# A change to a kernel

A Trainium2 kernel in raw Bass. Each change is traced through the code before it is run; then its result is given, and at the end why.

## The inputs

From the reference program:

~~~python
D_MODEL = 1024
BATCH = 1
SEQ = 256
DEPTH = 2
CHUNK = 64
N_META = 16
Q_BLOCK = 128
EPS = 1e-6
ROPE_THETA = 10000.0
RET_HEADS = 4
RET_QK_DIM = 128
RET_V_DIM = 128
RET_QK_W = RET_HEADS * RET_QK_DIM
RET_WIDTH = RET_HEADS * RET_V_DIM
MLA_HEADS = 4
MLA_NOPE = 128
MLA_ROPE = 64
MLA_V = 128
MLA_Q_RANK = 256
MLA_KV_RANK = 128
MLA_WIDTH = MLA_HEADS * MLA_V
MIX_WIDTH = RET_WIDTH + MLA_WIDTH
IN_SIZES = (RET_QK_W, RET_QK_W, RET_WIDTH, RET_WIDTH, MLA_Q_RANK, MLA_KV_RANK, MLA_ROPE)
D_IN = sum(IN_SIZES)
IN_SPLITS = tuple(int(s) for s in np.cumsum(IN_SIZES)[:-1])
D_FF = 3584
N_EXPERTS = 8
TOP_K = 2
N_DENSE = (DEPTH + 1) // 2
N_MOE = DEPTH // 2
kernel_name = "hybrid_retention_mla_moe_chunk_causal"
_drawn_inputs = setup_inputs
def setup_inputs(seed: int = 0) -> dict:
    key = jax.random.key(seed)
    ks = jax.random.split(key, 24)
    f32 = jnp.float32
    def nrm(k, shape, fan_in):
        return jax.random.normal(k, shape, f32) * (fan_in ** -0.5)
    def gain(k, shape):
        return 1.0 + 0.02 * jax.random.normal(k, shape, f32)
    return {
        "x": jax.random.normal(ks[0], (BATCH, SEQ, D_MODEL), f32),
        "meta_tokens": jax.random.normal(ks[1], (N_META, D_MODEL), f32),
        "attn_norm": gain(ks[2], (DEPTH, D_MODEL)),
        "w_in": nrm(ks[3], (DEPTH, D_MODEL, D_IN), D_MODEL),
        "q_norm": gain(ks[4], (DEPTH, MLA_Q_RANK)),
        "w_uq": nrm(ks[5], (DEPTH, MLA_Q_RANK, MLA_HEADS * (MLA_NOPE + MLA_ROPE)), MLA_Q_RANK),
        "kv_norm": gain(ks[6], (DEPTH, MLA_KV_RANK)),
        "w_ukv": nrm(ks[7], (DEPTH, MLA_KV_RANK, MLA_HEADS * (MLA_NOPE + MLA_V)), MLA_KV_RANK),
        "ret_out_gain": gain(ks[8], (DEPTH, RET_WIDTH)),
        "mla_out_gain": gain(ks[9], (DEPTH, MLA_WIDTH)),
        "w_out": nrm(ks[10], (DEPTH, MIX_WIDTH, D_MODEL), MIX_WIDTH),
        "ffn_norm": gain(ks[11], (DEPTH, D_MODEL)),
        "dense_w_gate": nrm(ks[12], (N_DENSE, D_MODEL, D_FF), D_MODEL),
        "dense_w_up": nrm(ks[13], (N_DENSE, D_MODEL, D_FF), D_MODEL),
        "dense_w_down": nrm(ks[14], (N_DENSE, D_FF, D_MODEL), D_FF),
        "router_w": nrm(ks[15], (N_MOE, D_MODEL, N_EXPERTS), D_MODEL),
        "moe_w_gate": nrm(ks[16], (N_MOE, N_EXPERTS, D_MODEL, D_FF), D_MODEL),
        "moe_w_up": nrm(ks[17], (N_MOE, N_EXPERTS, D_MODEL, D_FF), D_MODEL),
        "moe_w_down": nrm(ks[18], (N_MOE, N_EXPERTS, D_FF, D_MODEL), D_FF),
        "final_norm": gain(ks[19], (D_MODEL,)),
    }
def setup_inputs(seed=0):
    import zlib
    import numpy as np
    out = dict(_drawn_inputs(seed))
    spreads = {}
    factors = {'ret_out_gain': 4.641, 'final_norm': 8.163, 'q_norm': 3.572, 'ffn_norm': 3.396}
    for name, (base, spread) in spreads.items():
        noise = np.random.default_rng([zlib.crc32(name.encode()), seed]).standard_normal(out[name].shape)
        drawn = base * np.exp(spread * noise) if base else spread * noise
        out[name] = __import__('jax').numpy.asarray(drawn.astype(out[name].dtype))
    for name, factor in factors.items():
        out[name] = (out[name] * factor).astype(out[name].dtype)
    return out
~~~

## The kernel

This version passes the check below. Parts that the changes do not touch are left out, as marked.

~~~python
from contextlib import ExitStack
import numpy as np
import concourse.bass as bass
from concourse import mybir
F32 = mybir.dt.float32
F32R = mybir.dt.float32r
I32 = mybir.dt.int32
ALU = mybir.AluOpType
ACT = mybir.ActivationFunctionType
AX = mybir.AxisListType
P = 128
D = 1024
DK = D // P
META = 16
FRAMES = 256
L = META + FRAMES
CHUNK = 64
EPS = 1e-6
HEADS = 4
# ... lines 20 to 26 left out
TILES_OF = CAP // TOK
# ... lines 28 to 30 left out
GAIN_AT = 10144
# ... lines 32 to 49 left out
ROUNDS = -(-FRAMES // CAP)
PASSES = ROUNDS * EXPERTS
SLOT_COLS = PASSES + 1
# ... lines 53 to 60 left out
C_ROW = C_LOW + EXPERTS * EXPERTS
C_QUARTER = C_ROW + HEADS * P
C_COLS = C_QUARTER + 1
# ... lines 64 to 90 left out
def moe_cols(key):
    return 8 * FQ if key[0] == "w" else D * min(2, FF_TILES - 2 * key[2])
# ... lines 93 to 103 left out
def build(nc, stream, h0, gains, router_w, fnorm, consts, out):
    with ExitStack() as ctx:
        def sb(name, shape, dt=F32):
            return ctx.enter_context(nc.sbuf_tensor(name, shape, dt))
# ... lines 108 to 110 left out
        ring = sb("ring", [P, SLOTS, UNIT])
        w_hi = sb("w_hi", [P, HSLOTS, UNIT], F32R)
        w_lo = sb("w_lo", [P, HSLOTS, UNIT], F32R)
        moe_ring = nc.alloc_sbuf_tensor_at("moe_ring", [P, SLOTS + 2 * HSLOTS, UNIT], F32, offset=ring_at)
        hT = sb("hT", [P, DK, L])
        sq = sb("sq", [P, 8 * L])
        sq3 = sq[:, :].rearrange("p (k t) -> p k t", k=8)
        scratch = sb("scratch", [P, SCRATCH])
        parts_at = -(-nc.sbuf_base // 32) * 32
        parts = sb("parts", [P, 24 * L], F32R)
        parts_ring = nc.alloc_sbuf_tensor_at("parts_ring", [P, 24 * L], F32, offset=parts_at)
        half_a, half_b, half_c = [
            [parts[:, a:a + 4 * L].rearrange("p (k t) -> p k t", k=4) for a in (at, at + 4 * L)] for at in (0, 8 * L, 16 * L)]
        ad = parts[:, 16 * L:24 * L].rearrange("p (b f t) -> p b f t", b=4, f=2)
        ad_hi, ad_lo = [ad[:, 0], ad[:, 1]], [ad[:, 2], ad[:, 3]]
        rows_in_halves = [(half_b, half_c), (half_b, half_a), (half_b, half_a)]
        mla_parts, ret_parts = [half_a, half_c], [half_c, half_a]
        g_sb = sb("g_sb", [P, G_COLS])
        c_sb = sb("c_sb", [P, C_COLS])
        rw_sb = sb("rw_sb", [P, DK, EXPERTS])
        rw_gain = sb("rw_gain", [P, DK, EXPERTS])
        ones = sb("ones", [P, P])[:, :]
        warm = sb("warm", [P, 1])
        eps_sb = sb("eps_sb", [P, 1])
        nmx = sb("nmx", [P, HEADS, 3])
        sums = sb("sums", [P, HEADS, 3])
        rounds_sb = sb("rounds_sb", [P, 2], I32)
        r_row = sb("r_row", [P, L])
        cos_r, sin_r = sb("cos_r", [P, L]), sb("sin_r", [P, L])
        slot_sb = sb("slot_sb", [P, TILES_OF, SLOT_COLS, 3], I32)
        slot_gate = sb("slot_gate", [P, SLOT_COLS, TILES_OF])
        slot_norm = sb("slot_norm", [P, SLOT_COLS, TILES_OF])
# ... lines 143 to 148 stand in the diff
        norm_now = sb("norm_now", [P, TILES_OF])
# ... lines 150 to 156 stand in the diff
            a = scratch[:, at[0]:at[0] + n]
            at[0] += n
            assert at[0] <= SCRATCH, at[0]
            return a
        def carve3(a, b):
            return carve(a * b).rearrange("p (a b) -> p a b", a=a)
        qT, kT, rg = carve3(HEADS, L), carve3(HEADS, L), carve3(HEADS, L)
        qn, kn = carve3(HEADS, L), carve3(HEADS, L)
        rv, vm = carve3(3, 512), carve3(3, 512)
        qpe, kpe, ckv, cq = carve3(2, L), carve(L), carve(L), carve3(2, L)
        raw = carve3(3, L)
        turned = rg[:, 0:3, :]
        rot = carve(L)
        std = carve3(HEADS, L)
        STx, STy = carve3(2, DECAY), carve3(2, L)
        at[0] = 0
        a_dense, sil_dense = carve3(2, L), carve3(2, L)
        at[0] = 0
        acc = carve3(2, D)
        sil_moe = carve3(TILES_OF, FQ)
        ye = carve3(TILES_OF, 256)
        G = carve3(2, CAP)
        graded = carve(512)
        route = carve3(EXPERTS, 2)
# ... lines 181 to 188 left out
        res = carve3(2, D)
# ... lines 190 to 196 left out
        gain_row = scratch[:, GAIN_AT:GAIN_AT + D]
        x_rows = scratch[:, GAIN_AT + D:GAIN_AT + D + TILES_OF * 256].rearrange("p (s c) -> p s c", s=TILES_OF)
        slot_up2 = scratch[:, GAIN_AT + 2 * D - 4:GAIN_AT + 2 * D].rearrange("p (t i) -> p t i", t=2)
        res_quarters = ht_flat[:, TILES_OF * FQ:TILES_OF * FQ + 2 * D].rearrange("p (t d) -> p t d", t=2)
        back = scratch[:, GAIN_AT:GAIN_AT + 2 * D].rearrange("p (t d) -> p t d", t=2)
        res_flat = res[:, :, :].rearrange("p t d -> p (t d)")
        into_tokens = res_flat[:, 0:TILES_OF * FRAMES].rearrange("p (s n) -> p s n", s=TILES_OF)
        y_last = res_flat[:, TILES_OF * FRAMES:TILES_OF * (FRAMES + 256)].rearrange("p (s n) -> p s n", s=TILES_OF)
        place = scratch[:, GAIN_AT + 2 * D:GAIN_AT + 2 * D + 2 * EXPERTS].rearrange("p (t e) -> p t e", t=2)
        placed = scratch[:, GAIN_AT + 2 * D + 16:GAIN_AT + 2 * D + 32].rearrange("p (t e) -> p t e", t=2)
        slot_f = scratch[:, GAIN_AT + 2 * D + 32:GAIN_AT + 2 * D + 36].rearrange("p (t i) -> p t i", t=2)
        slot_up = scratch[:, GAIN_AT + 2 * D + 36:GAIN_AT + 2 * D + 40].rearrange("p (t i) -> p t i", t=2)
        fn_sb = scratch[:, GAIN_AT + 2 * D + 40:GAIN_AT + 3 * D + 40]
# ... lines 210 to 243 left out
        table_set, table_out, table_link, pair_set, slot_out, table_in = (
            sem("table_set"), sem("table_out"), sem("table_link"), sem("pair_set"), sem("slot_out"), sem("table_in"))
        ranked, gates_in = sem("ranked"), sem("gates_in")
        gates_ready, hn_out, rows_in, rows_set = sem("gates_ready"), sem("hn_out"), sem("rows_in"), sem("rows_set")
        acc_out, acc_in, back_zero, back_added = sem("acc_out"), sem("acc_in"), sem("back_zero"), sem("back_added")
# ... lines 249 to 253 left out
        def col(c, n=P):
            return c_sb[:, c:c + n]
        ident, tri = col(C_ID), col(C_TRI)
# ... lines 257 to 295 left out
        def _(sp):
# ... lines 297 to 316 left out
            def load_expert(it, e):
                for m, key in enumerate(MOE_ORDER):
# ... lines 319 to 336 left out
                    sp.wait_ge(w_used, it * EXPERT_UNITS + (MOE_SPLIT + m - MOE_SLOTS + 1))
# ... lines 338 to 342 left out
            load_expert(0, 0)
            sp.wait_ge(order_ready, 1)
            load_others(0)
            sp.wait_ge(rounds_ready, 1)
            rounds = sp.value_load(rounds_sb[0:1, 0:1], min_val=1, max_val=ROUNDS)
            with sp.If(rounds > 1):
                with sp.Fori(1, rounds) as r:
                    load_expert(r * EXPERTS, 0)
                    load_others(r)
            with sp.Else():
                sp.nop()
            sp.wait_ge(res_ready, 1)
            sp.dma_start(out[0:P, :], res[:, 0, :]).then_inc(out_stored, 16)
            sp.wait_ge(res_ready, 2)
            sp.dma_start(out[P:2 * P, 0:512], res[:, 1, 0:512]).then_inc(out_stored, 16)
            sp.wait_ge(out_stored, 48)
        @block.gpsimd
        def _(pool):
            nc.gpsimd.memset(ones, 1.0).then_inc(ones_set, 1)
            nc.gpsimd.memset(eps_sb[:], EPS).then_inc(ones_set, 1)
            nc.gpsimd.memset(nmx[:], 0.0).then_inc(ones_set, 1)
            nc.gpsimd.memset(sums[:], 1.0).then_inc(ones_set, 1)
            nc.gpsimd.memset(STy[:, :, :], 0.0).then_inc(meta_zero, 1)
            pool.wait_ge(gains_in, 16)
# ... lines 367 to 376 stand in the diff
            pool.wait_ge(const_in, 16)
# ... lines 378 to 384 stand in the diff
            pool.dma_start(fn_sb, fnorm[:, 0, :]).then_inc(fn_in, 16)
            table_step = [0]
            def step(ins):
                table_step[0] += 1
                ins.then_inc(table_link, 1)
                pool.wait_ge(table_link, table_step[0])
            def pick(dst, tmp, hot, values):
                step(nc.gpsimd.tensor_tensor(tmp, hot, values, ALU.mult))
                step(nc.gpsimd.tensor_tensor(tmp[:, :, 0:4], tmp[:, :, 0:4], tmp[:, :, 4:8], ALU.add))
                step(nc.gpsimd.tensor_tensor(tmp[:, :, 0:2], tmp[:, :, 0:2], tmp[:, :, 2:4], ALU.add))
                step(nc.gpsimd.tensor_tensor(dst, tmp[:, :, 0:1], tmp[:, :, 1:2], ALU.add))
            pool.wait_ge(ranked, 1)
            pick(v12[:, :, 0:1], gate, oh1, logit)
            pick(v12[:, :, 1:2], gate, oh2, logit)
            step(nc.gpsimd.tensor_tensor(v12[:, :, 2:3], v12[:, :, 1:2], v12[:, :, 0:1], ALU.subtract))
            pool.wait_ge(g_ready, 1)
            nc.gpsimd.tensor_tensor(v12[:, :, 2:3], v12[:, :, 2:3], dev_tok[:, :, 3:4], ALU.mult).then_inc(gexp_in, 1)
            pool.wait_ge(gained_ready, 4)
            for t in range(2):
                nc.gpsimd.tensor_copy(res_quarters[:, t, :].rearrange("p (q b c) -> p b q c", q=4, b=DK),
                                      res[:, t, :].rearrange("p (b q c) -> p b q c", b=DK, q=4)).then_inc(rows_set, 1)
            pool.wait_ge(rows_set, 3)
            pool.dma_start(hn_rows.rearrange("(t p) d -> p t d", t=2), res_quarters[:, :, :]).then_inc(hn_out, 16)
            step(nc.gpsimd.tensor_scalar(place, route[:, 0:EXPERTS, 0:2].rearrange("p e t -> p t e"), float(SLOT_COLS), None, ALU.mult))
            pool.wait_ge(order_ready, 1)
            step(nc.gpsimd.tensor_tensor(place, place, at_pass[:, :].unsqueeze(1).to_broadcast([P, 2, EXPERTS]), ALU.add))
            pick(slot_f[:, :, 0:1], placed, oh1, place)
            pick(slot_f[:, :, 1:2], placed, oh2, place)
            step(nc.gpsimd.tensor_scalar(slot_up, slot_f, float(CAP * SLOT_COLS), float(EXPERTS - CAP * SLOT_COLS), ALU.is_ge, ALU.mult))
            step(nc.gpsimd.tensor_scalar(slot_up2, slot_f, float(2 * CAP * SLOT_COLS), float(EXPERTS - CAP * SLOT_COLS), ALU.is_ge, ALU.mult))
            step(nc.gpsimd.tensor_tensor(slot_up, slot_f, slot_up, ALU.add))
            step(nc.gpsimd.tensor_tensor(slot_up, slot_up, slot_up2, ALU.add))
            step(nc.gpsimd.tensor_copy(tok_slot[:, :].rearrange("p (t i) -> p t i", t=2), slot_up))
            pair_gate = tok_pair[:, :, 1:2].bitcast(F32).rearrange("p (t i) n -> p t i n", t=2)
            pair_norm = tok_pair[:, :, 2:3].bitcast(F32).rearrange("p (t i) n -> p t i n", t=2)
            for i in range(2):
                nc.gpsimd.tensor_copy(pair_norm[:, :, i, :], dev_tok[:, :, 3:4]).then_inc(pair_set, 1)
            pool.wait_ge(gates_in, 1)
            nc.gpsimd.tensor_copy(pair_gate[:, :, 0, :], v12[:, :, 3:4]).then_inc(pair_set, 1)
            nc.gpsimd.tensor_copy(pair_gate[:, :, 1, :], v12[:, :, 2:3]).then_inc(pair_set, 1)
            pool.wait_ge(pair_set, 4)
            pool.wait_ge(table_out, 16)
            for n in range(4):
                pool.indirect_dma_start(
                    out=slot_rows, out_offset=bass.IndirectOffsetOnAxis(ap=tok_slot[:, n:n + 1], axis=0),
                    in_=tok_pair[:, n, :], in_offset=None).then_inc(slot_out, 16)
            pool.wait_ge(slot_out, 64)
            for q in range(4):
                pool.dma_start(slot_sb[TOK * q:TOK * (q + 1), :, :, :],
# ... lines 434 to 450 stand in the diff
                        out=x_rows[:, s, :], out_offset=None, in_=hn_quarters,
                        in_offset=bass.IndirectOffsetOnAxis(ap=row_of[:, s, n:n + 1], axis=0),
                        bounds_check=4 * FRAMES - 1, oob_is_err=False).then_inc(rows_in, 16)
            def add_rows(n):
# ... lines 455 to 462 stand in the diff
                        pool.wait_ge(xg_ready, TILES_OF * (n + 1))
                    rows_of(n + 1)
# ... lines 465 to 472 stand in the diff
            with pool.If(rounds > 1):
                for r in range(1, ROUNDS):
                    passes(r * EXPERTS)
                take_back(PASSES)
            with pool.Else():
                take_back(EXPERTS)
        @block.tensor
        def _(pe):
            used_up = []
            def release(i, inc, count=1):
                if inc is not None:
                    i.then_inc(inc, count)
                elif used_up:
                    i.then_inc(*used_up.pop(0))
                return i
            def mm(dst, lhsT, rhs, start, stop, inc=None, count=1):
                return release(nc.tensor.matmul(dst, lhsT, rhs, start=start, stop=stop), inc, count)
            def turn(dst, src, inc=None):
                n = src.shape[0]
                return release(nc.tensor.transpose(dst, src, ident[0:n, 0:n]), inc)
            def mm3(dst, sta, mov, start, stop, inc=None):
                mm(dst, sta[0], mov[0], start, False)
                mm(dst, sta[1], mov[0], False, False)
                mm(dst, sta[0], mov[1], False, stop, inc)
            def keep_clock(count, b=6):
                for _ in range(count):
# ... lines 499 to 502 left out
            def attention(layer):
# ... lines 504 to 625 left out
                def spread(name):
# ... lines 627 to 630 left out
                    mm(dst, col(C_ROW + h * P)[q, :], sq3[q, 2 * odd, f0:L], True, True, out_done)
# ... lines 632 to 802 left out
            def expert(it, last=False, tiles=range(TILES_OF), first=False):
                def arrival(key):
                    m = MOE_POS[key]
                    pe.wait_ge(slot_in[m % MOE_SLOTS], it * (16 * EXPERT_UNITS // MOE_SLOTS) + moe_arrivals(m))
# ... lines 807 to 809 left out
                def up(g):
                    if first and g == 1:
                        pe.wait_ge(order_ready, 1)
                    if g == 0:
                        pe.wait_ge(xg_ready, it * TILES_OF + TILES_OF)
                    for k in range(DK):
                        w = arrival(("w", g, k)).rearrange("p (q c) -> p q c", q=4)
                        for s in tiles:
                            if k == 0 and TILES_OF * g + s >= 5:
                                pe.wait_ge(e_af, it * (FF_GROUPS * TILES_OF) + TILES_OF * g + s - 4)
# ... lines 820 to 827 left out
                def down_tile(g, f, s, w, inc=None, count=1):
                    for q in range(4):
                        mm(bank[DOWN_BANKS[s]][TOK * q:TOK * (q + 1), 0:256], ht[:, g, s, f * TOK:(f + 1) * TOK],
                           w[:, f % 2, q * 256:(q + 1) * 256], g == 0 and f == 0, g == FF_GROUPS - 1 and f == FF_TILES - 1,
                           inc if q == 3 else None, count)
                def down(g):
                    for f in range(FF_TILES):
                        w = arrival(("d", g, f // 2)).rearrange("p (f n) -> p f n", n=D)
                        for s in tiles:
                            if f == 0:
                                pe.wait_ge(ht_ready, it * (FF_GROUPS * TILES_OF) + TILES_OF * g + s + 1)
                                if g == 0 and s == tiles[0]:
                                    pe.wait_ge(y_free, it + 1)
# ... lines 841 to 846 left out
                def down_last():
                    g = FF_GROUPS - 1
                    for f in range(FF_TILES):
                        w = arrival(("d", g, f // 2)).rearrange("p (f n) -> p f n", n=D)
                        for s in range(TILES_OF):
                            if f == 0:
                                pe.wait_ge(ht_ready, it * (FF_GROUPS * TILES_OF) + TILES_OF * g + s + 1)
# ... lines 854 to 886 left out
            for it in range(EXPERTS - 2):
                expert(it, tiles=range(TILES_OF - SMALL // TOK, TILES_OF) if it == 1 else range(TILES_OF), first=it == 0)
            pe.wait_ge(rounds_ready, 1)
            last = pe.value_load(rounds_sb[0:1, 1:2], min_val=EXPERTS - 1, max_val=PASSES - 1)
            with pe.Fori(EXPERTS - 2, last) as it:
                expert(it)
            expert(last, last=True)
        @block.scalar
        def _(act):
# ... lines 896 to 915 left out
            def row_root(n):
                act.wait_ge(ms_done, n + 1)
                A(std[:, 3, :], norm_bank(n)[:, 0:L], ACT.Sqrt, bias=eps_sb[:, 0:1], scale=1.0 / D).then_inc(std_ready, 1)
# ... lines 919 to 933 left out
            def attention(layer):
# ... lines 935 to 949 left out
                    A(dst[:, first_of(name, layer):], src(name), ACT.Sqrt, bias=eps_sb[:, 0:1], scale=1.0 / n).then_inc(out_free, 1)
                def keep_raw(name):
                    r = ROPES.index(name)
                    if r >= 3:
                        act.wait_ge(rope_done, layer * N_ROPES + r - 2)
                    s = src(name)
                    half = ROPE // 2 if "pe" in name else P // 2
                    c = slice(first_of(name, layer), L)
                    A(raw[:, r % 3, c], s, ACT.Copy)
                    for p in range(0, P, 2 * half):
                        A(turned[p:p + half, r % 3, c], s[p + half:p + 2 * half, :], ACT.Copy)
                        x = A(turned[p + half:p + 2 * half, r % 3, c], s[p:p + half, :], ACT.Copy)
                    x.then_inc(out_free, 1)
                def exps(h):
                    act.wait_ge(p1_ready, HEADS * layer + h + 1)
                    p = p_of(h)
                    for t, (rows, c0, c1) in enumerate(PROB_TILES[0:2 if layer else 3]):
                        x = A(p[0:rows, c0:c1], p[0:rows, c0:c1], ACT.Exp, bias=nmx[0:rows, h, t:t + 1], scale=SCALE,
                              accum_out=sums[0:rows, h, t:t + 1])
                    x.then_inc(exp_done, 1)
                def tables(h):
                    act.wait_ge(pt_done, HEADS * layer + h + 1)
                    x, y = bank[4 + 2 * (h % 2)], bank[5 + 2 * (h % 2)]
                    A(STx[:, h % 2, :], x[:, 0:3 * P], ACT.Copy)
# ... lines 974 to 980 stand in the diff
                row_root(2 * layer)
                act.wait_ge(std_ready, 2 * layer + 1)
                A(std[:, 2, :], std[:, 3, :], ACT.Square, scale=EPS ** 0.5).then_inc(eps_ready, 1)
                keep_square("cq0", cq[:, 0, :], sq3[:, 1, :])
                keep_square("cq1", cq[:, 1, :], sq3[:, 2, :])
                high(b + 4)
                keep_raw("q0")
                keep_raw("q1")
                mean("sckv", std[:, 0, :], KVR)
                mean("scq", std[:, 1, :], QR)
                high(b + 5)
                for name in ROPES[3:9]:
                    keep_raw(name)
                    if name == "q2":
                        act.wait_ge(mean_ready, layer + 1)
                        A(std[:, 0:2, :], std[:, 0:2, :], ACT.Sqrt).then_inc(mean_rooted, 1)
                    if name == "q3":
                        high(b + 6)
                for name in OUTS[OUTS.index("qpe0"):OUTS.index("kn0")]:
                    if name[1] == "n":
                        keep(name, qn[:, int(name[-1]), :])
                    else:
                        keep_raw(name)
# ... lines 1004 to 1064 left out
            def turn_copies():
                def copy(n):
                    part, t = n // 2, n % 2
                    act.wait_ge(tok_done, n + 1)
                    A(acc[:, t, part * 512:(part + 1) * 512], bank[4 * part + t][:, :], ACT.Copy).then_inc(tok_free, 1)
# ... lines 1070 to 1077 left out
                square(1)
                A(warm[:, :], eps_sb[:, :], ACT.Sqrt)
                square(2)
                square(3)
                copy(2)
                act.wait_ge(tok_sum, 1)
                A(dev_tok[:, :, 2:3], dev_tok[:, :, 2:3], ACT.Sqrt, bias=eps_sb[:, 0:1], scale=1.0 / D).then_inc(tok_std, 1)
                copy(3)
            def take_first(half):
                act.wait_ge(gt_done, half + 1)
                A(xt[:, :, half * P:(half + 1) * P].rearrange("p s (b t) -> p s b t", b=4),
                  bank[7 - half][:, 0:4 * CAP].rearrange("p (b s t) -> p s b t", b=4, s=TILES_OF), ACT.Copy).then_inc(xg_ready, 1 + half)
            def expert(it, final=False):
                A(norm_now[:, :], slot_norm[:, it, :], ACT.Copy).then_inc(norm_set, 1)
                act.wait_ge(norm_set, it + 1)
                for g in range(FF_GROUPS):
                    for s in range(TILES_OF):
                        if s < TILES_OF - 1:
                            act.wait_ge(e_gu, it * (FF_GROUPS * 2) + 2 * g + s + 1)
                        else:
                            act.wait_ge(w_used, it * EXPERT_UNITS + (MOE_SPLIT + MOE_POS["w", g, DK - 1] + 1))
                        if g:
                            act.wait_ge(e_af, it * (FF_GROUPS * TILES_OF) + TILES_OF * (g - 1) + s + 1)
                        A(sil_moe[:, s, :], bank[UP_BANKS[g][s]][:, 0:FQ], ACT.Silu, scale=norm_now[:, s:s + 1]).then_inc(e_silu, 1)
# ... lines 1102 to 1108 stand in the diff
                    else:
                        act.wait_ge(w_used, it * EXPERT_UNITS + (MOE_SPLIT + EXPERT_UNITS))
                    A(ye[:, s, :], bank[DOWN_BANKS[s]][:, 0:256], ACT.Copy, scale=slot_gate[:, it, s:s + 1]).then_inc(ye_ready, 1)
                A(warm[:, :], eps_sb[:, :], ACT.Copy).then_inc(y_free, 1)
            act.dma_start(g_sb[:, :], gains).then_inc(gains_in, 16)
            for q in range(4):
                act.dma_start(hT[:, 2 * q:2 * q + 2, :], h0[:, 2 * q:2 * q + 2, :]).then_inc(x_in[q], 16)
            act.wait_ge(ones_set, 4)
            A(warm[:, :], eps_sb[:, :], ACT.Sqrt)
            act.wait_ge(gains_in, 16)
            for q in range(4):
                high_piece(PIECES[q])
                row_high(0, 2 * q)
                row_high(0, 2 * q + 1)
            high_piece(PIECES[4])
            high_piece(PIECES[5])
            for k in range(DK):
                row_square(k)
            high(2)
            attention(0)
            n = SPLIT_OF[DENSE_AT]
            rows(1, late=(n - 1, n), mid=(n + 1,))
            row_root(1)
            high(n + 2)
# ... lines 1133 to 1144 left out
            act.wait_ge(table_set, 5)
            last = act.value_load(rounds_sb[0:1, 1:2], min_val=EXPERTS - 1, max_val=PASSES - 1)
            with act.Fori(0, last) as it:
                expert(it)
# ... lines 1149 to 1153 left out
            def square(n):
# ... lines 1155 to 1157 left out
                A(ht_flat[:, n * 512:(n + 1) * 512], acc[:, t, c], ACT.Square, scale=D ** -0.5, accum_out=fin[:, t, half:half + 1]).then_inc(fsq, 1)
# ... lines 1159 to 1167 left out
            A(res[:, 1, 512:D], graded, ACT.Copy, scale=fin[:, 1, 3:4]).then_inc(last_half, 1)
            act.wait_ge(last_half, 1)
            act.dma_start(out[P:2 * P, 512:D], res[:, 1, 512:D]).then_inc(out_stored, 16)
        @block.vector
        def _(dve):
# ... lines 1173 to 1196 left out
            def half_squares(n):
                dve.wait_ge(sq_ready, n * DK + 4)
                V.tensor_tensor(sq3[:, 2:4, :], sq3[:, 0:2, :], sq3[:, 2:4, :], ALU.add).then_inc(half_summed, 1)
            def sum_squares(n):
                dve.wait_ge(sq_ready, n * DK + DK)
                link(V.tensor_tensor(sq3[:, 6:8, :], sq3[:, 4:6, :], sq3[:, 6:8, :], ALU.add))
                dve.wait_ge(half_summed, n + 1)
                link(V.tensor_tensor(sq3[:, 2:4, :], sq3[:, 2:4, :], sq3[:, 6:8, :], ALU.add))
                V.tensor_tensor(sq3[:, 3, :], sq3[:, 2, :], sq3[:, 3, :], ALU.add).then_inc(sq_summed, 1)
# ... lines 1206 to 1208 left out
            def attention(layer):
# ... lines 1210 to 1212 left out
                def rope(r):
# ... lines 1214 to 1220 left out
                    cos, sin = (col(C_COS64, L), col(C_SIN64, L)) if "pe" in name else (cos_r[:, :], sin_r[:, :])
# ... lines 1222 to 1231 left out
                    if name == "kpe":
                        link(V.tensor_tensor(dst, dst, rot[:, c], ALU.add))
                        V.tensor_tensor(dst, dst, r_row[:, :], ALU.mult).then_inc(rope_done, 1)
                    else:
                        V.tensor_tensor(dst, dst, rot[:, c], ALU.add).then_inc(rope_done, 1)
# ... lines 1237 to 1242 left out
                def mask_max(h):
# ... lines 1244 to 1246 left out
                    x = V.tensor_tensor(p[:, 0:MASK], ps[:, 0:MASK], mask, ALU.add)
# ... lines 1248 to 1252 left out
                    for t, (rows, c0, c1) in enumerate(PROB_TILES[0:2 if layer else 3]):
                        link(V.tensor_reduce(nmx[0:rows, h, t:t + 1], p[0:rows, c0:c1], axis=AX.X, op=ALU.max))
# ... lines 1255 to 1281 left out
                V.tensor_tensor(cos_r[:, :], col(C_COS, L), r_row[:, :], ALU.mult)
                link(V.tensor_tensor(sin_r[:, :], col(C_SIN, L), r_row[:, :], ALU.mult))
# ... lines 1284 to 1289 left out
                V.tensor_tensor(std[:, 0:2, :], std[:, 0:2, :], std[:, 2:3, :].to_broadcast([P, 2, L]), ALU.add).then_inc(mean_ready, 1)
# ... lines 1291 to 1327 left out
                V.tensor_tensor(rg[:, 0:3, f0:L], rg[:, 0:3, f0:L], r_row[:, f0:L].unsqueeze(1).to_broadcast([P, 3, L - f0]),
# ... lines 1329 to 1356 left out
                for d in range(DK):
# ... lines 1358 to 1361 left out
                    V.tensor_tensor(hT[:, d, p0:L], hT[:, d, p0:L], bank[(d + 4) % 8][:, p0:L], ALU.add).then_inc(h_added, 1)
# ... lines 1363 to 1377 left out
            def gained(part):
                dve.wait_ge(gain_in, 16)
                s = slice(part * 512, (part + 1) * 512)
                for t in range(2):
                    dve.wait_ge(tok_free, 2 * part + t + 1)
                    V.tensor_tensor(res[:, t, s], acc[:, t, s], gain_row[:, s], ALU.mult).then_inc(gained_ready, 1)
            def dense():
                def add(c, ds):
                    for d in ds:
# ... lines 1387 to 1389 left out
                        V.tensor_tensor(hT[:, d, :], hT[:, d, :], bank[4 + d % 4][:, 0:L], ALU.add).then_inc(h_added, 1)
                for m, (kind, c) in enumerate(FFN_ORDER):
# ... lines 1392 to 1396 left out
                    if kind == "u":
                        dve.wait_ge(silu_done, c + 1)
                        link(V.tensor_tensor(sil_dense, sil_dense, r_row[:, :].unsqueeze(1).to_broadcast([P, 2, L]), ALU.mult))
# ... lines 1400 to 1404 left out
                        if c:
                            add(c - 1, range(4))
                        dve.wait_ge(a_hi_ready, c + 1)
                        V.tensor_tensor(ad_lo[c % 2], a_dense, ad_hi[c % 2].bitcast(F32), ALU.subtract).then_inc(a_ready, 1)
                        if c:
                            add(c - 1, range(4, 8))
                    if m < FFN_UNITS - 2:
                        low(n)
                for d in range(DK):
                    add(CHUNKS - 1, (d,))
# ... lines 1415 to 1417 left out
            def routing():
# ... lines 1419 to 1423 left out
                la = logit.unsqueeze(2).to_broadcast([P, 2, E, E])
                lb = logit.unsqueeze(3).to_broadcast([P, 2, E, E])
                earlier = col(C_LOW, E * E).rearrange("p (a b) -> p a b", a=E).unsqueeze(1).to_broadcast([P, 2, E, E])
# ... lines 1427 to 1430 left out
                link(V.tensor_tensor(ca, ca, cb, ALU.add))
                link(V.tensor_reduce(rank, ca, axis=AX.X, op=ALU.add))
                link(V.tensor_scalar(sel, rank, 2.0, None, ALU.is_lt), sel_ready)
                dve.wait_ge(tok_square, 4)
                V.tensor_tensor(dev_tok[:, :, 2:3], dev_tok[:, :, 0:1], dev_tok[:, :, 1:2], ALU.add).then_inc(tok_sum, 1)
                V.tensor_scalar(far, sel, -4096.0, 4096.0, ALU.mult, ALU.add)
# ... lines 1437 to 1439 left out
                for t in range(2):
                    x = V.tensor_tensor(route[:, 0:E, t], far[:, t, :], bank[2][:, t * E:(t + 1) * E], ALU.add)
# ... lines 1442 to 1444 left out
                for t in range(2):
                    x = V.tensor_scalar(G[:, t, :], col(C_IOTA, CAP), route[:, 0, t:t + 1], dev_tok[:, t, 3:4],
# ... lines 1447 to 1450 left out
                link(V.tensor_scalar(v12[:, :, 3:4], v12[:, :, 2:3], 1.0, None, ALU.add))
# ... lines 1452 to 1454 left out
            def ordering():
                E = EXPERTS
                number, total = col(C_IOTA, E), bank[3][:, 0:E]
# ... lines 1458 to 1460 left out
                link(V.scalar_tensor_tensor(out=key[:, :], in0=total, scalar=float(E), in1=number, op0=ALU.mult, op1=ALU.add))
                link(V.tensor_reduce(smallest[:, 3:4], key[:, 1:E], axis=AX.X, op=ALU.min))
                link(V.tensor_scalar(least[:, :], key[:, :], smallest[:, 3:4], None, ALU.is_equal))
                V.scalar_tensor_tensor(out=v_total, in0=least[:, :], scalar=float(CAP - SMALL), in1=total, op0=ALU.mult, op1=ALU.add)
                link(V.tensor_tensor(key[:, :], least[:, :], number, ALU.mult))
                V.tensor_reduce(cnt[:, 0:1], v_total, axis=AX.X, op=ALU.max)
                link(V.tensor_reduce(which, key[:, :], axis=AX.X, op=ALU.add))
                V.tensor_scalar(behind, which, -1.0, float((CAP - SMALL) * SLOT_COLS + 1), ALU.mult, ALU.add)
                V.tensor_scalar(next_up, which, 1.0, None, ALU.add)
                V.tensor_scalar(cnt[:, 1:2], cnt[:, 0:1], float(CAP), float(PASSES - EXPERTS), ALU.is_gt, ALU.mult)
                V.tensor_scalar(cnt[:, 2:3], cnt[:, 0:1], float(CAP), float(ROUNDS - 1), ALU.is_gt, ALU.mult)
                link(V.tensor_scalar(key[:, :], number, which, None, ALU.is_lt))
                V.tensor_scalar(rounds_sb[:, 1:2], cnt[:, 1:2], EXPERTS - 1.0, None, ALU.add)
                V.tensor_scalar(rounds_sb[:, 0:1], cnt[:, 2:3], 1.0, None, ALU.add).then_inc(rounds_ready, 1)
                V.tensor_scalar(v_total, number, next_up, None, ALU.is_lt)
                link(V.tensor_tensor(key[:, :], key[:, :], number, ALU.add))
                link(V.tensor_tensor(order_sb[:, :, 0], number, v_total, ALU.subtract))
                V.scalar_tensor_tensor(out=at_pass[:, 1:E], in0=least[:, 1:E], scalar=behind, in1=key[:, 1:E],
                                       op0=ALU.mult, op1=ALU.add)
                link(V.tensor_copy(order_sb[:, 1, :], which), order_ready)
            def add_out(j):
                t, half = j % 2, j // 2
                dve.wait_ge(sc_out, half + 1)
                a = acc[:, t, half * 512:(half + 1) * 512].rearrange("p (q c) -> p q c", q=2)
                V.tensor_tensor(a, a, banks[:, 2 * half:2 * half + 2, t * 256:(t + 1) * 256], ALU.add).then_inc(acc_added, 1)
            def expert(it, final=False):
                if final:
                    dve.wait_ge(hn_out, 16)
                    for s in range(TILES_OF):
                        for t in range(2):
                            x = V.tensor_scalar(into_tokens[:, s, t * P:(t + 1) * P], col(C_IOTA), slot_tok[:, it, t, s:s + 1],
                                                slot_gate[:, it, s:s + 1], ALU.is_equal, ALU.mult)
                    x.then_inc(tokens_set, 1)
                for g in range(FF_GROUPS):
                    if g == 1:
                        dve.wait_ge(hn_out, 16)
                    for s in range(TILES_OF):
                        n = TILES_OF * g + s + 1
                        dve.wait_ge(e_silu, it * (FF_GROUPS * TILES_OF) + n)
                        V.scalar_tensor_tensor(out=a_moe[:, s, :], in0=bank[UP_BANKS[g][s]][:, FQ:2 * FQ], scalar=slot_norm[:, it, s:s + 1],
                                               in1=sil_moe[:, s, :], op0=ALU.mult, op1=ALU.mult).then_inc(e_af, 1)
# ... lines 1502 to 1509 stand in the diff
                dve.wait_ge(rows_in, it * (16 * TILES_OF) + 16 * TILES_OF)
                for s in range(TILES_OF):
                    V.transpose(xt[:, s, :], x_rows[:, s, :]).then_inc(xg_ready, 1)
            link(V.memset(rot, 0.0))
            dve.wait_ge(gains_in, 16)
            for q in range(4):
                low_piece(PIECES[q])
                row_low(0, 2 * q)
                row_low(0, 2 * q + 1)
            low_piece(PIECES[4])
            low_piece(PIECES[5])
            half_squares(0)
            sum_squares(0)
            low(2)
            attention(0)
            row_scale(1)
            low(SPLIT_OF[DENSE_AT] + 2)
            dense()
            low(SPLIT_OF[ATTN1_AT] + 1)
            half_squares(2)
            sum_squares(2)
            low(SPLIT_OF[ATTN1_AT] + 2)
            attention(1)
            routing()
            dve.wait_ge(rounds_ready, 1)
            dve.wait_ge(table_set, 5)
            last = dve.value_load(rounds_sb[0:1, 1:2], min_val=EXPERTS - 1, max_val=PASSES - 1)
            with dve.Fori(0, last) as it:
                expert(it)
            expert(last, final=True)
            def eps_of(t):
                dve.wait_ge(fsq, t + 1)
                V.tensor_scalar(fin[:, t, 2:3], fin[:, t, 0:1], EPS, None, ALU.add).then_inc(fin_eps, 1)
# ... lines 1543 to 1549 stand in the diff
            add_out(2)
            eps_of(1)
            add_out(3)
            for t in range(2):
                if t:
                    dve.wait_ge(acc_added, 4)
                    V.tensor_tensor(graded, acc[:, 1, 512:D], fn_sb[:, 512:D], ALU.mult).then_inc(graded_ready, 1)
                dve.wait_ge(fstd, t + 1)
                V.reciprocal(fin[:, t, 3:4], fin[:, t, 3:4]).then_inc(fin_scale, 1)
                dve.wait_ge(fin_scale, t + 1)
                c = slice(0, 512 if t else D)
                V.scalar_tensor_tensor(out=res[:, t, c], in0=acc[:, t, c], scalar=fin[:, t, 3:4], in1=fn_sb[:, c],
                                       op0=ALU.mult, op1=ALU.mult).then_inc(res_ready, 1)
def _tables():
    f = np.float32
    pos = np.arange(L, dtype=f)
    def angles(dim):
        inv = f(10000.0) ** (-np.arange(0, dim, 2, dtype=f) / f(dim))
        ang = (pos[:, None] * inv[None, :]).astype(f)
        return np.cos(ang).astype(f).T, np.sin(ang).astype(f).T
    c = np.zeros((P, C_COLS), f)
    cos, sin = angles(P)
    c[:, C_COS:C_COS + L], c[:, C_SIN:C_SIN + L] = np.tile(cos, (2, 1)), np.concatenate([-sin, sin])
    cos, sin = angles(ROPE)
# ... lines 1574 to 1577 left out
    c[:, C_QUARTER] = np.arange(P) // TOK
# ... lines 1579 to 1597 left out
def kernel(**inputs):
# ... lines 1599 to 1607 left out
    for layer in range(2):
        at = 0 if layer == 0 else ATTN1_AT
        rq, rk, rv, rg, cq, ckv, kr = _np.split(x["w_in"][layer], [512, 1024, 1536, 2048, 2304, 2432], axis=1)
        units[at] = cols(_np.concatenate([ckv, kr, kr], axis=1))
# ... lines 1612 to 1618 left out
        uq = _np.concatenate([uq[:, :, P:].reshape(QR, HEADS * ROPE), uq[:, :, :P].reshape(QR, HEADS * P)], axis=1)
# ... lines 1620 to 1625 left out
    def ffn(at, gate, up, down):
        for n, (kind, c) in enumerate(FFN_ORDER):
            if kind == "d":
                units[at + n] = down[256 * c:256 * (c + 1)].reshape(2, P, D).transpose(1, 0, 2).reshape(P, UNIT)
# ... lines 1630 to 1632 left out
    for e in range(EXPERTS):
        gate, up = [x[n][0, e].reshape(DK, P, FF_GROUPS, 4, FQ) for n in ("moe_w_gate", "moe_w_up")]
        down = x["moe_w_down"][0, e].reshape(FF_GROUPS, 4, FF_TILES, TOK, D)
        for m, (kind, g, i) in enumerate(MOE_ORDER):
            if kind == "w":
                w = _np.stack([y[i, :, g] for y in (gate, up)], axis=2)
            else:
                w = down[g, :, 2 * i:2 * i + 2].transpose(0, 2, 1, 3).reshape(P, -1, D)
# ... lines 1641 to 1643 left out
    gains = _np.concatenate([lanes(x[n]) for n in ("attn_norm", "ffn_norm", "ret_out_gain", "mla_out_gain", "q_norm", "kv_norm")], axis=1)
    h0 = _np.concatenate([x["meta_tokens"], x["x"][0]], axis=0).T.reshape(DK, P, L).transpose(1, 0, 2)
    arrays = {
        "stream": units, "h0": h0, "gains": gains,
        "router_w": x["router_w"][0].reshape(DK, P, EXPERTS).transpose(1, 0, 2),
        "fnorm": _np.broadcast_to(_np.stack([x["final_norm"], x["ffn_norm"][1]]), (P, 2, D)), "consts": consts,
# ... lines 1650 to 1652 left out
    args = [nc.dram_tensor(k, v.shape, _mybir.dt.float32, kind="ExternalInput").ap() for k, v in arrays.items()]
    args.append(nc.dram_tensor("out", (FRAMES, D), _mybir.dt.float32, kind="ExternalOutput").ap())
    build(nc, *args)
    r = _run(nc, [arrays], core_ids=[0])
    return _np.asarray(r.results[0]["out"]).reshape(1, FRAMES, D)
~~~

## The check

Each version is built for the chip and then run in the instruction-level simulator with its race detector on. The run must end, and the outputs must be finite and agree with the reference within bounds. A version can fail by a data race, a semaphore race, a deadlock, NaN or inf, wrong values, a read of memory that it has not written, or a refusal by the build. The simulator fills memory that was never written with NaN and refuses most reads of bytes that still belong to an earlier tile. The race detector takes semaphore waits and drains, with what follows from them, as order. Queue order serves between TensorE's matmuls and transposes, except in the row-tile case below; on another engine it does not order a compute instruction's write after an earlier compute instruction's read, whatever the distance. It also counts as data races, when nothing orders them, two engines on one PSUM bank and 32-partition quadrant, reads included; two matmuls from different row tiles of one tiling mode into one bank and quadrant; and two Pool instructions in which different Q7 cores both read or both write the same 16 partitions, the cores being counted from each operand's start partition. A wait on an engine's compute instruction covers its earlier compute instructions. Most reads of SBUF or PSUM bytes last written under another tensor's name are refused, padding included.

## Change 1, to the kernel above

~~~diff
--- before.py
+++ after.py
@@ -143,6 +143,7 @@
         slot_tok = sb("slot_tok", [P, SLOT_COLS, 2, TILES_OF])
         row_f = sb("row_f", [P, TILES_OF, SLOT_COLS])
         row_of = sb("row_of", [P, TILES_OF, SLOT_COLS], I32)
+        part_of = sb("part_of", [P, TILES_OF, SLOT_COLS], I32)
         order_sb = sb("order_sb", [P, EXPERTS, 1], I32)
         at_pass = sb("at_pass", [P, EXPERTS])
         key, least, smallest = sb("key", [P, EXPERTS]), sb("least", [P, EXPERTS]), sb("smallest", [P, 4])
@@ -150,7 +151,7 @@
         tok_pair = sb("tok_pair", [P, 4, 3], I32)
         tok_slot = sb("tok_slot", [P, 4], I32)
         hn_rows = nc.dram_tensor("hn_rows", (FRAMES, D), F32).ap()
-        acc_rows = nc.dram_tensor("acc_rows", (FRAMES, D), F32).ap()
+        part_rows = nc.dram_tensor("part_rows", (2 * FRAMES, D), F32).ap()
         slot_rows = nc.dram_tensor("slot_rows", (CAP * SLOT_COLS, 3), I32).ap()
         at = [0]
         def carve(n):
@@ -367,10 +368,10 @@
             pool.wait_ge(rw_in, 16)
             g = g_sb[:, G_FFN + DK:G_FFN + 2 * DK].unsqueeze(2).to_broadcast([P, DK, EXPERTS])
             nc.gpsimd.tensor_tensor(rw_gain[:, :, :], rw_sb[:, :, :], g, ALU.mult).then_inc(rw_ready, 1)
-            nc.gpsimd.iota(slot_sb[:, 0, :, 0:1], [[0, SLOT_COLS]], base=FRAMES, channel_multiplier=1).then_inc(table_set, 1)
+            nc.gpsimd.iota(slot_sb[:, 0, :, 0:1], [[0, SLOT_COLS]], base=2 * FRAMES, channel_multiplier=1).then_inc(table_set, 1)
             nc.gpsimd.memset(slot_sb[:, 0, :, 1:3], 0).then_inc(table_set, 1)
             for t in range(2):
-                nc.gpsimd.iota(tok_pair[:, 2 * t:2 * t + 2, 0:1], [[0, 2]], base=t * P, channel_multiplier=1).then_inc(table_set, 1)
+                nc.gpsimd.iota(tok_pair[:, 2 * t:2 * t + 2, 0:1], [[FRAMES, 2]], base=t * P, channel_multiplier=1).then_inc(table_set, 1)
             nc.gpsimd.memset(slot_norm[:, 0:1, :], 1.0).then_inc(table_set, 1)
             pool.wait_ge(table_set, 5)
             pool.dma_start(slot_rows.rearrange("(c n) w -> c n w", c=CAP), slot_sb[0:CAP, 0, :, :]).then_inc(table_out, 16)
@@ -378,7 +379,8 @@
             pool.wait_ge(a_ready, 1)
             nc.gpsimd.memset(back[:, :, :], 0.0).then_inc(back_zero, 1)
             pool.wait_ge(back_zero, 1)
-            pool.dma_start(acc_rows.rearrange("(t p) d -> p t d", t=2), back[:, :, :]).then_inc(acc_out, 16)
+            for i in range(2):
+                pool.dma_start(part_rows[i * FRAMES:(i + 1) * FRAMES, :].rearrange("(t p) d -> p t d", t=2), back[:, :, :]).then_inc(acc_out, 16)
             pool.wait_ge(gain_in, 16)
             pool.wait_ge(tok_free, 2)
             nc.gpsimd.memset(x_rows[:, :, :], 0.0).then_inc(rows_set, 1)
@@ -434,17 +436,21 @@
                                slot_rows.rearrange("(s t n) w -> t s n w", s=TILES_OF, t=TOK)).then_inc(table_in, 16)
             pool.wait_ge(table_in, 64)
             step(nc.gpsimd.tensor_copy(row_f[:, :, :].unsqueeze(3), slot_sb[:, :, :, 0:1]))
+            tok_f = slot_tok[:, :, 0, :].rearrange("p n s -> p s n")
+            step(nc.gpsimd.tensor_scalar(tok_f, row_f[:, :, :], float(FRAMES), -float(FRAMES), ALU.is_ge, ALU.mult))
+            step(nc.gpsimd.tensor_tensor(tok_f, row_f[:, :, :], tok_f, ALU.add))
             step(nc.gpsimd.tensor_scalar(row_f[:, :, :], row_f[:, :, :], 4.0, col(C_QUARTER, 1), ALU.mult, ALU.add))
+            step(nc.gpsimd.tensor_copy(part_of[:, :, :], row_f[:, :, :]))
+            step(nc.gpsimd.tensor_scalar(row_f[:, :, :], tok_f, 4.0, col(C_QUARTER, 1), ALU.mult, ALU.add))
             step(nc.gpsimd.tensor_copy(row_of[:, :, :], row_f[:, :, :]))
             by_pass = slot_sb[:, :, :, :].rearrange("p s n w -> p n s w")
             nc.gpsimd.tensor_copy(slot_norm[:, 1:SLOT_COLS, :].unsqueeze(3), by_pass[:, 1:SLOT_COLS, :, 2:3].bitcast(F32)).then_inc(gates_ready, 1)
             nc.gpsimd.tensor_copy(slot_gate[:, :, :].unsqueeze(3), by_pass[:, :, :, 1:2].bitcast(F32)).then_inc(gates_ready, 1)
-            step(nc.gpsimd.tensor_copy(slot_tok[:, :, 0, :].unsqueeze(3), by_pass[:, :, :, 0:1]))
             nc.gpsimd.tensor_scalar(slot_tok[:, :, 1, :], slot_tok[:, :, 0, :], float(P), None, ALU.subtract).then_inc(gates_ready, 1)
             pool.wait_ge(gates_ready, 3)
             pool.wait_ge(hn_out, 16)
             hn_quarters = hn_rows.rearrange("r (q c) -> (r q) c", q=4)
-            acc_quarters = acc_rows.rearrange("r (q c) -> (r q) c", q=4)
+            part_quarters = part_rows.rearrange("r (q c) -> (r q) c", q=4)
             def rows_of(n):
                 for s in range(TILES_OF):
                     pool.indirect_dma_start(
@@ -455,8 +461,8 @@
                 for s in range(TILES_OF):
                     pool.wait_ge(ye_ready, TILES_OF * n + s + 1)
                     pool.indirect_dma_start(
-                        out=acc_quarters, out_offset=bass.IndirectOffsetOnAxis(ap=row_of[:, s, n:n + 1], axis=0),
-                        in_=ye[:, s, :], in_offset=None, bounds_check=4 * FRAMES - 1, oob_is_err=False, compute_op=ALU.add).then_inc(acc_out, 16)
+                        out=part_quarters, out_offset=bass.IndirectOffsetOnAxis(ap=part_of[:, s, n:n + 1], axis=0),
+                        in_=ye[:, s, :], in_offset=None, bounds_check=8 * FRAMES - 1, oob_is_err=False).then_inc(acc_out, 16)
             def passes(first):
                 for n in range(first, first + EXPERTS):
                     if n:
@@ -465,8 +471,11 @@
                     if n:
                         add_rows(n - 1)
             def take_back(count):
-                pool.wait_ge(acc_out, 16 + 16 * TILES_OF * (count - 1))
-                pool.dma_start(back[:, :, :], acc_rows[0:FRAMES, :].rearrange("(t p) d -> p t d", t=2)).then_inc(acc_in, 16)
+                pool.wait_ge(acc_out, 32 + 16 * TILES_OF * (count - 1))
+                for i in range(2):
+                    if i:
+                        pool.wait_ge(back_added, 1)
+                    pool.dma_start(back[:, :, :], part_rows[i * FRAMES:(i + 1) * FRAMES, :].rearrange("(t p) d -> p t d", t=2)).then_inc(acc_in, 16)
             passes(0)
             pool.wait_ge(rounds_ready, 1)
             rounds = pool.value_load(rounds_sb[0:1, 0:1], min_val=1, max_val=ROUNDS)
@@ -974,7 +983,7 @@
                     A(STy[0:META, h % 2, f0:L], y[0:META, f0:L], ACT.Copy).then_inc(pt_free, 1)
                 act.wait_ge(sq_summed, 2 * layer + 1)
                 if layer:
-                    act.wait_ge(acc_out, 16)
+                    act.wait_ge(acc_out, 32)
                 keep_square("ckv", ckv, sq3[:, 0, :])
                 high(b + 3)
                 keep_raw("kpe")
@@ -1102,7 +1111,7 @@
                 if final:
                     return
                 act.wait_ge(gates_ready, 3)
-                act.wait_ge(acc_out, it * (16 * TILES_OF) + 16)
+                act.wait_ge(acc_out, it * (16 * TILES_OF) + 32)
                 for s in range(TILES_OF):
                     if s < TILES_OF - 1:
                         act.wait_ge(y_done, it * 2 + s + 1)
@@ -1502,8 +1511,11 @@
                         dve.wait_ge(e_af, it * (FF_GROUPS * TILES_OF) + n)
                         V.transpose(ht[:, g, s, :], a_moe[:, s, :]).then_inc(ht_ready, 1)
                 if final:
-                    dve.wait_ge(acc_in, 16)
-                    V.tensor_tensor(acc[:, :, :], acc[:, :, :], back[:, :, :], ALU.add).then_inc(back_added, 1)
+                    for i in range(2):
+                        dve.wait_ge(acc_in, 16 * (i + 1))
+                        if i:
+                            dve.wait_ge(back_added, 1)
+                        V.tensor_tensor(acc[:, :, :], acc[:, :, :], back[:, :, :], ALU.add).then_inc(back_added, 1)
                     return
                 dve.wait_ge(w_used, it * EXPERT_UNITS + (MOE_SPLIT + MOE_POS["w", FF_GROUPS - 1, DK - 1] + 1))
                 dve.wait_ge(gates_ready, 3)
@@ -1543,7 +1555,7 @@
             dve.wait_ge(y_tile, 2)
             V.tensor_copy(y_last[:, 1, :], bank[DOWN_BANKS[1]][:, 0:256]).then_inc(y_moved, 1)
             dve.wait_ge(fn_in, 16)
-            dve.wait_ge(back_added, 1)
+            dve.wait_ge(back_added, 2)
             add_out(0)
             add_out(1)
             eps_of(0)
~~~

### Trace

1. Hunks in order.
 - `part_of`: new I32 tile `[P, TILES_OF, SLOT_COLS]`.
 - `acc_rows` (256 rows) becomes `part_rows` (512 rows) in DRAM.
 - Empty-slot iota base goes from 256 to 512; the `tok_pair` iota pattern becomes `[[FRAMES, 2]]`.
 - Two zeroing DMAs from `back` replace one, so `acc_out` reaches 32.
 - Index chain: `tok_f` (a view of `slot_tok`), `row_f`, `part_of`, `row_of`; the old copy into `slot_tok` goes.
 - `add_rows`: plain scatter by `part_of`, bound 2047.
 - `take_back`: two loads into `back` with a `back_added` wait between.
 - ACT: `acc_out` waits move from +16 to +32.
 - DVE final: two additions into `acc`, then `back_added` is awaited at 2.

2. Constants. `e_gu` counts 2 per group for `s < TILES_OF - 1`, so TILES_OF is 3. Slot tables cover 32 rows in each of four quarters, so TOK is 32 and CAP is 96. ROUNDS is ceil(256/96) = 3, PASSES is 24 and SLOT_COLS is 25. `part_of` takes 3*25*4 = 300 bytes per partition. The ring sizes are left out, so no total can be formed; the growth is small.

3. Row ids. `tok_pair[:, 2t+i, 0]` becomes 128t + p + 256i: the first choice of token 200 (t=1, p=72) is 200 and its second is 456. Each (token, choice) pair has one row, so no two valid slots share a row. Empty slots hold 512 + p with p from 0 to 95, which is 512 to 607.

4. Do the indices survive the chain? `tok_f` first holds -256 where `row_f >= 256` and 0 elsewhere, then `row_f` is added: 200 gives 200, 456 gives 200, 512 gives 256, 607 gives 351. `row_f` becomes 4*row + quarter and is copied to `part_of`: 456 in quarter 3 gives 1827; an empty slot gives at least 2048, beyond `8 * FRAMES - 1` = 2047, and is dropped. Then `row_f` is rewritten from `tok_f`: 200 gives 800 to 803; empty gives at least 1024, beyond the gather bound 1023. All these values are exact in fp32.

5. Is the chain ordered on Pool? The Trainium skill's GPSIMD page says that consecutive Pool instructions do not act as a barrier between the Q7 cores. Each new instruction is wrapped in `step`, which increments `table_link` and waits for it. Thus the `part_of` copy has completed before `row_f` is overwritten, and `tok_f` has completed before it is read. All operands start at partition 0. The views match: `slot_tok[:, :, 0, :]` as "p n s -> p s n" is `[P, 3, 25]`, like `row_f`. Everything is in SBUF, and the mult/add form with `col(C_QUARTER, 1)` was already used on this engine.

6. The removed copy filled `slot_tok[:, :, 0, :]`; who fills it now? The `tok_f` steps do, before `slot_tok[:, :, 1, :]` subtracts 128 from it. The final DVE expert compares plane 0 and plane 1 with an iota of 0 to 127. Token 200 gives 200 and 72, which matches only t=1. An empty slot gives 256 or more and 128 or more, matching neither. Non-final passes wait `gates_ready` 3, whose last increment follows the `tok_f` steps, so the final read is ordered.

7. Can a plain scatter conflict with another? Within a pass the three DMAs run unordered but write different rows, since one expert's slots hold different pairs. The four scatters into `slot_rows` already rely on disjoint indices the same way: `tok_slot` sends each pair to its own slot. Between passes ACT waits `it*48 + 32` before writing `ye`, and Pool waits `ye_ready` before each scatter. Pass 0 needs 32, both zeroing DMAs; pass 1 needs 80; pass 6 needs 320. Later scatters cannot raise the count early, because their `ye` lies behind that very wait.

8. Does `back` stay intact under two zeroing DMAs? Carving puts `raw` at 10144 = GAIN_AT, then `rot` and `std`, which lie in `back` (10144 to 12191). Layer 1 of ACT waits `acc_out` 32 before its first writes there; DVE's rope follows ACT's `out_free`. Pool's later `memset(x_rows)` waits `tok_free` 2, which ACT gives after layer 1, so it follows both reads. The load that raises `gain_in` stands in left-out lines. The region it fills holds `raw` and `std` in layer 1, so it has to come after their last use; its exact wait is not visible.

9. `take_back` on a one-round run: count is 8 and `add_rows` has run for passes 0 to 6. Increments are 32 + 48*7 = 368; the wait is 32 + 16*3*7 = 368. With three rounds it is 32 + 48*23 = 1136 on both sides. The first load also overwrites `x_rows`: Pool's `xg_ready` wait at 24, before `rows_of(8)`, covers pass 7's transposes.

10. Could the two loads clash or hang? Load 0 raises `acc_in` to 16. DVE adds and raises `back_added` to 1. Pool then issues load 1, so 16 can come only from load 0. DVE waits 32 and its own `back_added` 1 before the second read-modify-write of `acc`, which orders that pair too. `back_added` becomes 2 and `add_out(0)` waits for 2. Nothing that Pool waits for depends on the later DVE code, so no cycle arises.

11. Are the values complete? Both halves of `part_rows` were zeroed, so rows belonging to the last pass read as 0; that pass still comes through `into_tokens` and `add_out`. A token's two contributions sit in rows r and r + 256, and both are added to tile t. Only the fp32 summation order changes. Every row that is read has been written by the zeroing DMAs, so there is no unwritten read.

12. Forecast: no printed line yields a failure. The riskiest new access is the second load into `back`, closed by `pool.wait_ge(back_added, 1)` after DVE's read. What remains open is the unseen wait in front of the gain-row load and the SBUF total. A pass is expected.

Verdict before the run: it passes the check (chance of passing: 84 in 100).

### Result

The version passed the check. It also gave the right result on a Trainium2 chip.

## Why change 1 passed

A near version failed with a semaphore race:

~~~text
SemaphoreRace: Activation (I-13312) waits for semaphore $220 acc_out >= 16, which can be met by Pool (I-1627) (incremented it to 16) and also by Pool (I-1628) (incremented it to 32): on hardware the wait may pass after either.
~~~

From that version to this one:

~~~diff
--- before.py
+++ after.py
@@ -984,5 +984,5 @@
                 act.wait_ge(sq_summed, 2 * layer + 1)
                 if layer:
-                    act.wait_ge(acc_out, 16)
+                    act.wait_ge(acc_out, 32)
                 keep_square("ckv", ckv, sq3[:, 0, :])
                 high(b + 3)
~~~

The easiest break is the semaphore `acc_out`. The change issues two zeroing DMAs from `back`, each with `.then_inc(acc_out, 16)`, and nothing waits between them. The columns of `back` become layer 1 working space: `raw` starts at 10144, which is GAIN_AT, and ACT writes it in `keep_raw("kpe")`. ACT must therefore know that both DMAs have finished reading. Only `act.wait_ge(acc_out, 32)` says so, because 32 needs both full increments.

The near version kept `act.wait_ge(acc_out, 16)`. Its message names that wait and two Pool increments, to 16 and to 32; the 8th hunk is the only line that differs. I-1627 and I-1628 are likely the two zeroing DMAs. With one DMA, in the kernel before the change, 16 meant that DMA alone.

The rule comes from the message, and the Trainium skill's DMA page supports it: the writes of two DMAs are not ordered with each other, and two in flight on one semaphore can fill a count before either has landed. On a chip the near version could let ACT overwrite `back` while a DMA still reads it, leaving nonzero rows in `part_rows` (not run).

The later counts follow: ACT waits `it * (16 * TILES_OF) + 32`, and `take_back` waits 368 or 1136, each the sum of every earlier increment.

The trace in hindsight. Steps 7 and 8 decided it: "Pass 0 needs 32, both zeroing DMAs", and layer 1 waits 32 before writing `raw`. Step 9's counts recount: 32 + 48*7 = 368 and 32 + 48*23 = 1136.

Step 8 has two false details. It says of `raw`, `rot` and `std` that they "lie in `back` (10144 to 12191)". `std` runs from 11232 to 12319, so its last 128 columns lie outside; the overlap argument still holds. It also says that the region filled by the load that raises `gain_in` holds `raw` and `std`: `gain_row` runs from 10144 to 11167, which is `raw` and the first 208 columns of `rot`, and no column of `std` lies in it.

Two doubts rested on left-out lines: the wait before the gain-row load (step 8) and the SBUF total (step 2). The passing run settles both for the checker; the chip run gave the right result.

To carry over. When one DMA that increments a semaphore is split into several with no wait between them, raise every wait on that semaphore whose count includes that DMA's increment by the increments that the split adds, including a wait that only guards reuse of the DMA's source buffer.
